# A change to a kernel

A Trainium2 kernel in raw Bass. Each change is traced through the code before it is run; then its result is given, and at the end why.

## The inputs

From the reference program:

~~~python
D_MODEL = 1024
BATCH = 1
SEQ = 512
DEPTH = 1
CHUNK = 64
RET_HEADS = 4
RET_QK_DIM = 256
RET_V_DIM = 256
RET_QK = RET_HEADS * RET_QK_DIM
RET_V = RET_HEADS * RET_V_DIM
POOL_WINDOWS = (2, 4, 8, 16)
POOL_GROUPS = 4
POOL_GROUP_DIM = 256
POOL_WIDTH = POOL_GROUPS * POOL_GROUP_DIM
N_BRANCH = 2
IN_WIDTH = 2 * RET_QK + 2 * RET_V + POOL_WIDTH + N_BRANCH * D_MODEL
D_FF = 2816
ROPE_BASE = 10000.0
NORM_EPS = 1e-6
FFN_RES_WEIGHT = 0.5
D_MIX = D_MODEL
D_CONV = D_MIX // 2
CONV_GROUPS = 8
CONV_GROUP_DIM = D_CONV // CONV_GROUPS
CONV_WIDTH = 3
GDN_HEADS = 4
GDN_HEAD_DIM = (D_MIX - D_CONV) // GDN_HEADS
GDN_WIDTH = GDN_HEADS * GDN_HEAD_DIM
GDN_CONV_WIDTH = 4
GDN_CHUNK = 64
D_IN_PROJ = 3 * D_CONV + 4 * GDN_WIDTH + 2 * GDN_HEADS
_drawn_inputs = setup_inputs
def setup_inputs(seed=0):
    out = dict(first_inputs(seed))
    for name, value in second_inputs(seed + 1).items():
        if name != "x":
            out[name + "_2"] = value
    return out
def setup_inputs(seed=0):
    import zlib
    import numpy as np
    out = dict(_drawn_inputs(seed))
    spreads = {}
    factors = {'norm_ffn1': 3.792,
     'norm_mix': 2.679,
     'gate_bias': 8.0,
     'pool_scale': 4.948,
     'norm_ffn2': 5.662,
     'gdn_dt_bias_2': 64.0,
     'gdn_out_norm_2': 3.844,
     'ffn2_norm_2': 3.477,
     'gdn_A_log_2': 8.0}
    for name, (base, spread) in spreads.items():
        noise = np.random.default_rng([zlib.crc32(name.encode()), seed]).standard_normal(out[name].shape)
        drawn = base * np.exp(spread * noise) if base else spread * noise
        out[name] = __import__('jax').numpy.asarray(drawn.astype(out[name].dtype))
    for name, factor in factors.items():
        out[name] = (out[name] * factor).astype(out[name].dtype)
    return out
~~~

## The kernel

This version passes the check below. Parts that the changes do not touch are left out, as marked.

~~~python
from contextlib import ExitStack
import numpy as np
import concourse.bass as bass
from concourse import mybir
F32 = mybir.dt.float32
F32R = mybir.dt.float32r
ALU = mybir.AluOpType
ACT = mybir.ActivationFunctionType
P = 128
S = 512
D = 1024
KD = D // P
# ... lines 13 to 21 left out
HI_SLOTS = 4
# ... lines 23 to 25 left out
TILES = 8
NPLAIN = (2, 1, 1, 2)
PRE = ((), (0, 1, 2), (0, 1, 2), ())
# ... lines 29 to 74 left out
RAW, LO, LOADS, LOADED, FREED = {}, {}, [], {}, {}
_free = {slot: -1 for slot in range(BUFFERS)}
_times = {slot: 0 for slot in range(BUFFERS)}
def _take(name, load, slots=BUFFERS):
# ... lines 79 to 85 left out
    after, _free[slot] = _free[slot], NB
# ... lines 87 to 126 left out
ONCE = ("rows", "kk", "qk", "turnl", "turna", "ks", "qs", "vn", "su", "av", "turno", "kn", "ka", "lb", "qsum", "turnk", "turnv",
        "csum", "chi", "clo", "sqq", "kc", "ve", "exp", "lt", "at", "ya", "yb", "vnc", "oq", "osq", "ort", "oh", "csq", "crt",
# ... lines 129 to 168 left out
RING = {job: int(bank) for job, bank in zip([job for job in PE_ORDER if job[0] in BANKED and job not in
                                             [("ab", (part,)) for part in range(1, 4)]], BANKS)}
VEC = {}
NV = 0
# ... lines 173 to 198 left out
def build(nc, weights, x_t, vectors, const0, const1, const2, out):
    with ExitStack() as ctx:
# ... lines 201 to 211 left out
        at = 0
        h, at = sbuf_at("h", at, [KD, S])
        x_hi, at = sbuf_at("x_hi", at, [KD, S], F32R)
        x_lo, at = sbuf_at("x_lo", at, [KD, S], F32R)
        wide = 4 * TILES * P
        w_at = [at + i * wide for i in range(4)]
        at += 4 * wide
        w_hi, at = sbuf_at("w_hi", at, [HI_SLOTS, TILES * P], F32R)
        square_r, _ = sbuf_at("square_r", at, [2, S], F32R)
        square, at = sbuf_at("square", at, [2, S])
        sumsq, at = sbuf_at("sumsq", at, [S])
        root, at = sbuf_at("root", at, [8])
        inv, at = sbuf_at("inv", at, [8])
        rstd, at = sbuf_at("rstd", at, [S])
        vec, at = sbuf_at("vec", at, [NV])
        cst, at = sbuf_at("cst", at, [NC0])
        rtok, at = sbuf_at("rtok", at, [8])
        w_ab, at = sbuf_at("w_ab", at, [KD, 16], F32R)
        ones_r, at = sbuf_at("ones_r", at, [P], F32R)
        gain3, at = sbuf_at("gain3", at, [KD])
        arena = (at + 2047) // 2048 * 2048
# ... lines 233 to 243 left out
        xm_f, _ = sbuf_at("xm_f", a, [KD // 2, 4, S // 2])
# ... lines 245 to 264 left out
        p_raw, b = sbuf_at("p_raw", a, [2, PADP + S])
# ... lines 266 to 343 left out
        x_mixed = sem("x_mixed")
# ... lines 345 to 363 left out
        sq_summed = sem("sq_summed")
# ... lines 365 to 486 left out
        for name in (["norm0", "norm1"] + [f"ret{i}" for i in range(HEADS)] + ["norm2", "norm3", "norm3b",
# ... lines 488 to 490 left out
        for name in (["norm0", "norm1"] + [f"ret{i}" for i in range(HEADS)] + ["norm2", "norm3b", "norm3", "norm4",
# ... lines 492 to 494 left out
        for name in (["norm0", "norm1"] + [f"ret{i}" for i in range(HEADS)] + ["norm2", "norm3", "norm3b", "norm4",
# ... lines 496 to 509 left out
        def _(sp):
            def load(i):
                slot, after = LOADS[i]
                if after >= 0:
                    sp.wait_ge(block_done, after + 1)
# ... lines 515 to 535 left out
        def _(pe):
# ... lines 537 to 546 left out
            def dense(n, a, hi, lo, middle=None, tiles=None, at=3, later=None):
                take_block(n)
                take_bank(a)
                for k in range(KD):
                    if tiles:
                        pe.wait_ge(tiles, k + 1)
                    last = product(n, k, acc[a % 4][:, :], hi[:, k, :], lo[:, k, :], k == 0, k == KD - 1)
                    if k == at and middle:
                        middle()
                    if k == 4 and later:
                        later()
                last.then_inc(block_done, 1)
# ... lines 559 to 569 left out
            def split_sum(name, pair=None):
                pair = square_r if pair is None else pair
                if SPLIT[name] == 0:
                    pe.wait_ge(rounded, 1)
                pe.wait_ge(sum_lo, SPLIT[name] + 1)
                if SUM[name]:
                    pe.wait_ge(rooted, SUM[name])
                if name == "ret0":
                    pe.wait_ge(tok_copied, 1)
                if name == "norm5":
                    pe.wait_ge(factors, FACTOR["e_q"])
                pe.matmul(sums[:, :], ones_r[:, :], pair[:, 1, :], start=True, stop=False)
                pe.matmul(sums[:, :], ones_r[:, :], pair[:, 0, :], start=False, stop=True).then_inc(summed, 1)
# ... lines 583 to 587 left out
            def operands(i, k):
                even, odd = 2 * k, 2 * k + 1
                if i == P1:
                    return x_hi[:, even, t1], x_lo[:, even, t1]
                if i == P2:
                    return x_hi[:, odd, t1], x_lo[:, odd, t1]
                if i == P3:
                    return x_hi[:, odd, t2], x_lo[:, odd, t2]
# ... lines 596 to 631 left out
            def plain_first(f, n, a):
                r = FFN_NORM[f]
                for k in range(KD):
# ... lines 635 to 640 left out
                    last = product(n, k, acc[0], x_hi[:, k, :], x_lo[:, k, :], k == 0, k == KD - 1)
                last.then_inc(block_done, 1)
                dense(n + 1, a + 1, x_hi, x_lo, middle=(lambda: split_sum(f"norm{r}")) if f else None,
                      at={1: 2, 2: 1, 3: 4}.get(f, 0))
                def second_sum():
                    if f == 0:
                        split_sum("norm0")
                    if f == 2:
                        pe.wait_ge(h_chain, 1)
                        split_sum("norm3b", square2_r)
                dense(n + 2, a + 2, x_hi, x_lo, middle=second_sum, at=0 if f else 3)
                dense(n + 3, a + 3, x_hi, x_lo)
# ... lines 653 to 676 left out
            def ffn(f):
                for p in range(2):
                    drain = OUT0[f"ffn{f}_in{p}"]
                    for i, (d, n0, plain) in enumerate(doubles(f, p)):
                        if plain and i == 0:
                            plain_first(f, n0, drain)
                        elif plain:
                            for b in range(4):
                                dense(n0 + b, drain + b, x_hi, x_lo)
# ... lines 686 to 689 left out
            def last_sum(t):
                if t == 0:
                    pe.wait_ge(rooted, SUM["norm5"] + 1)
                    pe.wait_ge(sq_summed, 7 * KD - 1)
# ... lines 694 to 723 left out
            def gated_mix(phase, hi, lo):
                first, out0 = FIRST[phase], OUT0[phase]
                for j, (kind, m) in enumerate(GATED):
                    if kind == "gate":
                        if phase == "ret_up" and m == 0:
                            tail = f"ret{HEADS - 1}"
                            dense(first, out0, x_hi, x_lo, middle=lambda: split_sum(tail), at=4)
                        else:
                            dense(first + j, out0 + j, x_hi, x_lo)
                    else:
                        if m == 0 and phase == "pool_up":
                            pe.wait_ge(drained, OUT0["pool_mix"] + 8)
                        dense(first + j, out0 + j, hi, lo, tiles=mix_done if m == 0 and phase == "ret_up" else None)
            emptied = {}
            ring = [acc[2], acc[3]] + mixb
            def take(job, semaphore, value):
                at = RING[job]
                if at in emptied:
                    pe.wait_ge(*emptied[at])
                elif at < 2:
                    pe.wait_ge(drained, OUT0["gdn"])
                emptied[at] = (semaphore, value)
                return ring[at]
            def piece(i):
# ... lines 748 to 751 left out
                if j < MIX2:
                    o, kk, last_kk = j, k, KD - 1
                    hi, lo = x_hi[:, k, :], x_lo[:, k, :]
# ... lines 755 to 768 left out
            def norm_four(i):
                split_sum("norm4")
            def token_four(i):
                token_turn("norm4")
            def ab(part):
# ... lines 774 to 778 left out
                for k in (2 * part, 2 * part + 1):
                    pe.matmul(bank[0:16, :], w_ab[:, k, :], x_hi[:, k, :], start=k == 0, stop=False)
                    last = pe.matmul(bank[0:16, :], w_ab[:, k, :], x_lo[:, k, :], start=False, stop=k == KD - 1)
# ... lines 782 to 898 left out
                for hd in range(HEADS):
                    last = pe.matmul(bank[:, hd * P:(hd + 1) * P], chunk(y_inv_t, c)[:, hd, :], v_tk[:, c, hd, :],
                                     start=True, stop=True)
                last.then_inc(vn_done, 1)
            def state_update(c):
                bank = take(("su", (c,)), state_done, c + 1)
                pe.wait_ge(vn_copied, c + 1)
                pe.wait_ge(k_dec, c + 1)
                for hd in range(HEADS):
                    last = pe.matmul(bank[:, hd * P:(hd + 1) * P], k_tk[:, c, hd, :], v_tk[:, c, hd, :],
                                     start=True, stop=True)
                last.then_inc(su_done, 1)
            def values_out(c):
                bank = take(("av", (c,)), o_done, c + 1)
                pe.wait_ge(vn_copied, c + 1)
                pe.wait_ge(at_copied, c + 1)
                for hd in range(HEADS):
                    last = pe.matmul(bank[:, hd * P:(hd + 1) * P], chunk(decay_a, c)[:, hd, :], v_tk[:, c, hd, :],
                                     start=True, stop=True)
                last.then_inc(o_sum_done, 1)
            def turn_o(c):
                bank = take(("turno", (c,)), o_gated, c + 1)
                pe.wait_ge(o_normed, c + 1)
                turn(bank, level_mp, c).then_inc(o_turned, 1)
            def conv_sum(i):
                bank = take(("csum", (i,)), c_mean, i + 1)
                pe.wait_ge(c_rest, i + 1)
                pe.wait_ge(group_done, 1)
                pe.matmul(bank[:, :], group_r[:, :], c_gate_r[:, i % 2, :], start=True, stop=False)
                pe.matmul(bank[:, :], group_r[:, :], square_r[:, i % 2, :], start=False, stop=True).then_inc(spread, 1)
            stages = dict(d=piece, norm=norm_four, tok=token_four, ab=ab, turnab=turn_ab, cum=cum, qsum=q_sum,
                          turnk=turn_k, turnv=turn_v, rows=rows, kk=key_products, qk=query_products, turnl=turn_l,
                          turna=turn_a, turnx=turn_x, first=first, second=second, ks=key_state, qs=query_state,
                          vn=new_values, su=state_update, av=values_out, turno=turn_o, csum=conv_sum)
            pe.wait_ge(cleared, 1)
            for i in range(IDLE):
                pe.matmul(sums[:, :], f_gate[:, 0, 0:P], f_gate[:, 1, :], start=True, stop=True)
            ffn(0)
            n, a = FIRST["pool_in"], OUT0["pool_in"]
            for k in range(KD):
                pe.wait_ge(x_done, KD + k + 1)
                if k == 0:
                    take_block(n)
# ... lines 942 to 950 stand in the diff
                n, a = FIRST[("v", "v2")[half]], OUT0[("v", "v2")[half]]
                for part in range(4):
                    b = n + part
                    take_block(b)
                    for kk in range(2):
                        k = 2 * part + kk
                        w = slice(kk * S, (kk + 1) * S)
                        for t in range(NT):
                            x = slice(t * P, (t + 1) * P)
                            if k == 0:
                                take_bank(a + t)
                            pe.matmul(acc[t][:, :], x_hi[:, k, x], w_hi[:, b % HI_SLOTS, w], start=k == 0, stop=False)
                            pe.matmul(acc[t][:, :], x_lo[:, k, x], w_hi[:, b % HI_SLOTS, w], start=False, stop=False)
                            last = pe.matmul(acc[t][:, :], x_hi[:, k, x], w_lo[LO[b]][:, w], start=False,
                                             stop=k == KD - 1)
                            if k == KD - 1 and t < NT - 1:
                                last.then_inc(v_bank, 1)
                    last.then_inc(block_done, 1)
            values(0)
            for j in range(4):
                dense(FIRST["pool_in2"] + j, OUT0["pool_in2"] + j, x_hi, x_lo)
            values(1)
            n, a = FIRST["pool_mix"], OUT0["pool_mix"]
            for g in range(4):
                pe.wait_ge(pooled_done, 2 * g + 2)
                take_block(n + g)
                for m in range(2):
                    take_bank(a + 2 * g + m)
                    for k in range(2):
                        last = product(n + g, 2 * k + m, acc[(a + 2 * g + m) % 4][:, :],
                                       pooled_hi[:, 2 * g + k, :], pooled_lo[:, 2 * g + k, :], k == 0, k == 1)
                last.then_inc(block_done, 1)
            gated_mix("pool_up", mix_hi, mix_lo)
            n, a = FIRST["heads"], OUT0["heads"]
            for hd in range(HEADS):
                b, o = n + 6 * hd, a + 6 * hd
                for j in range(2):
                    dense(b + j, o + j, x_hi, x_lo)
                if hd:
                    split_sum(f"ret{hd - 1}")
                for j in range(2, 5):
                    dense(b + j, o + j, x_hi, x_lo)
                def scores(i):
# ... lines 994 to 1008 left out
                dense(b + 5, o + 5, x_hi, x_lo, middle=early_scores, later=later_scores, at=0)
# ... lines 1010 to 1057 left out
        def _(act):
# ... lines 1059 to 1074 left out
            def square_of(r, m):
                i = KD * r + m
                if i >= 2:
                    act.wait_ge(sq_summed, i - 1)
# ... lines 1079 to 1086 left out
            def early_round(f, m):
                if m and m % 2 == 0 and m // 2 - 1 in PRE[f]:
                    round_mixed(f, m // 2 - 1)
            def residual(r, m, ready):
# ... lines 1091 to 1095 left out
                act.activation(x_hi[:, m, :], h[:, m, :], ACT.Copy, scale=gain_of(r, m)).then_inc(x_hi_done, 1)
# ... lines 1097 to 1103 left out
            def last_tile():
                m = KD - 1
                act.wait_ge(sq_summed, 7 * KD - 2)
# ... lines 1107 to 1129 left out
            def round_norm(r):
                round_sum(f"norm{r}", sumsq[:, :], sq_summed, KD * (r + 1))
# ... lines 1132 to 1192 left out
            def ffn(f):
                after = [1, 3, 4, 6][f]
                for p in range(2):
# ... lines 1196 to 1218 left out
                    for u in range(2 * HALVES[p]):
# ... lines 1220 to 1223 left out
                        if p:
                            for m in range(KD):
                                if OUT_END[p][m] // 8 == u:
                                    if after == 6 and m == KD - 1:
                                        last_tile()
                                    else:
                                        residual(after, m, (h_added, 16 * f + 8 + m + 1))
                                        if after == 3:
# ... lines 1232 to 1266 left out
            for i, (begin, end) in enumerate(X_PARTS):
                act.wait_ge(x_loaded[i], 16)
                for m in range(begin, end):
                    act.activation(x_hi[:, m, :], h[:, m, :], ACT.Copy, scale=vcol("norm_ffn1", m)).then_inc(x_hi_done, 1)
# ... lines 1271 to 1274 left out
            for m in range(KD):
                if m >= 4:
                    act.wait_ge(sq_summed, m - 3)
# ... lines 1278 to 1288 left out
            for j in range(16):
                split(n + j + LEAD)
                if j == 0:
                    round_norm(1)
                    take_root("norm1", 1.0 / D, rstd[:, :])
# ... lines 1294 to 1463 left out
            stages = dict(w=split_next, nhi=norm_round, nroot=norm_root, abc=ab_copy, abx=ab_functions,
                          cumx=cum_functions, left=left_exp, grp=group_round, sg=silu, ka=key_diagonal, sqq=square_q, rk=key_root,
                          kc=key_copy, exp=decay_exp, at=scores_turned, vnc=new_copy, tp=first_tap,
# ... lines 1467 to 1472 left out
            def mixed_square(m):
                act.wait_ge(sq_summed, KD * 5 + m - 1)
                act.activation(square[:, m % 2, :], h[:, m, :], ACT.Square).then_inc(sq_done, 1)
            for m in range(KD):
                act.wait_ge(drained, a + m + 1)
                act.activation(x_hi[:, m, :], h[:, m, :], ACT.Copy, scale=vcol("ffn2_norm_2", m)).then_inc(x_hi_done, 1)
# ... lines 1479 to 1488 left out
        def _(dve):
# ... lines 1490 to 1525 left out
                if n + 1 in DOUBLE_AT and DOUBLE_AT[n + 1][1] == P1:
                    weight_sum(DOUBLE_AT[n + 1][0], "s3")
                if n in DOUBLE_AT:
                    d, i = DOUBLE_AT[n]
                    if i in (P1, P2, P7):
                        weight_sum(d, {P1: "s2", P2: "s4", P7: "s1"}[i])
            def prepare(n):
                before(n)
                split(n)
            def mix_tokens(f, j):
                r = FFN_NORM[f]
                even, odd = gain_of(r, 2 * j), gain_of(r, 2 * j + 1)
                dve.wait_ge(b22_done, 4 * f + j + 1)
                dve.scalar_tensor_tensor(xm_f[:, j, U3, :], h[:, 2 * j, t2], even, xm_f[:, j, U3, :], ALU.mult,
                                         ALU.subtract).then_inc(x_mixed, 1)
                dve.tensor_tensor(xm_f[:, j, U1, :], h[:, 2 * j, t1], h[:, 2 * j, t2], ALU.subtract)
                dve.wait_ge(x_mixed, 12 * f + 3 * j + 1)
                dve.scalar_tensor_tensor(xm_f[:, j, T2, :], h[:, 2 * j, t1], even, xm_f[:, j, U3, :], ALU.mult,
                                         ALU.subtract).then_inc(x_mixed, 1)
                dve.wait_ge(x_mixed, 12 * f + 3 * j + 2)
                dve.scalar_tensor_tensor(xm_f[:, j, U4, :], h[:, 2 * j + 1, t1], odd, xm_f[:, j, T2, :], ALU.mult,
                                         ALU.subtract).then_inc(x_mixed, 1)
            def mixed_rest(f, j):
                dve.wait_ge(xm_hi_done, 4 * f + j + 1)
                dve.tensor_tensor(xm_lo[:, j, T2:U1, :], xm_f[:, j, T2:U1, :], xm_hi[:, j, T2:U1, :].bitcast(F32), ALU.subtract)
                dve.scalar_tensor_tensor(xm_lo[:, j, U1, :], xm_f[:, j, U1, :], gain_of(FFN_NORM[f], 2 * j),
                                         xm_hi[:, j, U1, :].bitcast(F32), ALU.mult, ALU.subtract).then_inc(xm_done, 1)
            def add_square(r, m):
                i = KD * r + m
                dve.wait_ge(sq_done, i + 1)
                if m == 0:
                    dve.wait_ge(summed, SUM[f"norm{r}"])
                    dve.tensor_copy(sumsq[:, :], square[:, 0, :]).then_inc(sq_summed, 1)
                else:
                    dve.wait_ge(sq_summed, i)
                    dve.tensor_tensor(sumsq[:, :], sumsq[:, :], square[:, m % 2, :], ALU.add).then_inc(sq_summed, 1)
                if r == 3:
                    dve.wait_ge(sq2_done, m + 1)
                    if m == 0:
                        dve.tensor_copy(sumsq2[:, :], square2[:, 0, :]).then_inc(sq2_summed, 1)
                    else:
                        dve.wait_ge(sq2_summed, m)
                        dve.tensor_tensor(sumsq2[:, :], sumsq2[:, :], square2[:, m % 2, :], ALU.add).then_inc(sq2_summed, 1)
# ... lines 1569 to 1575 stand in the diff
                dve.scalar_tensor_tensor(x_lo[:, m, :], h[:, m, :], gain_of(r, m), x_hi[:, m, :].bitcast(F32),
                                         ALU.mult, ALU.subtract).then_inc(x_done, 1)
            def add_tile(f, p, m):
                out0 = OUT0[f"ffn{f}_out{p}"]
                end, value = tile_end(f, p, m)
                if f == 2 and p == 0:
                    dve.scalar_tensor_tensor(h[:, m, :], h[:, m, :], vcol("norm_final", m), r_one[:, :], ALU.mult,
                                             ALU.mult).then_inc(h_final, 1)
                dve.wait_ge(END[end], value)
                dve.scalar_tensor_tensor(f_tmp[:, m % 2, :], acc[m % 4], 0.5, rstd[:, :], ALU.mult,
                                         ALU.mult).then_inc(drained, 1)
                if f == 2 and p == 0:
                    dve.wait_ge(h_final, m + 1)
                dve.wait_ge(drained, out0 + m + 1)
                dve.tensor_tensor(h[:, m, :], h[:, m, :], f_tmp[:, m % 2, :], ALU.add).then_inc(h_added, 1)
            def rest_sum(name, whole, pair=None):
                pair = square_r if pair is None else pair
                dve.wait_ge(sum_hi, SPLIT[name] + 1)
                dve.tensor_tensor(pair[:, 0, :], whole, pair[:, 1, :].bitcast(F32), ALU.subtract).then_inc(sum_lo, 1)
            def rest_norm(r):
                rest_sum(f"norm{r}", sumsq[:, :])
            def add_ret(hd):
                dve.wait_ge(ret_copied, 2 * hd + 2)
                dve.tensor_tensor(square[:, 0, :], square[:, 0, :], square[:, 1, :], ALU.add).then_inc(ret_normed, 1)
            def rest_ret(hd):
                dve.wait_ge(ret_normed, 3 * hd + 1)
                rest_sum(f"ret{hd}", square[:, 0, :])
            def last_tile():
                m, a = KD - 1, OUT0["ffn3_out1"] + KD - 1
                def evacuate_half(t):
                    half = slice(t * S // 2, (t + 1) * S // 2)
                    dve.wait_ge(tail_pe, TAIL_PE["done", t])
                    step(dve.scalar_tensor_tensor(f_tmp[:, m % 2, half], acc[(a + t) % 4][:, half], 0.5, rstd[:, half],
                                                  ALU.mult, ALU.mult))
                    dve.tensor_tensor(h[:, m, half], h[:, m, half], f_tmp[:, m % 2, half], ALU.add).then_inc(tail_dve, 1)
                def inverse(t):
                    dve.wait_ge(tail_act, TAIL_ACT["root", t])
                    dve.reciprocal(inv[:, 2 * t:2 * t + 2], root[:, 2 * t:2 * t + 2]).then_inc(tail_dve, 1)
                def scaled(t, tiles):
                    half = slice(t * S // 2, (t + 1) * S // 2)
                    dve.wait_ge(tail_pe, TAIL_PE["spread", t])
                    for i in tiles:
                        dve.wait_ge(y_scaled, i + 1 if i < m else KD + t)
# ... lines 1619 to 1656 left out
            def plain_first(f, d, n0, a):
# ... lines 1658 to 1670 left out
                if f:
                    mixed_rest(f, 0)
                else:
                    mix_tokens(f, 0)
                gate_plain(d, n0 + 2, a, 1)
                mix_tokens(f, 2 if f else 1)
                prepare(n0 + 5)
                mixed_rest(f, 1 if f else 0)
                up_plain(d, n0 + 3, a, 1)
            def plain_next(f, d, n0, a):
                prepare(n0 + 2)
                mix_tokens(f, 3 if f else 2)
                gate_plain(d, n0, a, 0)
                hidden_rest(d - 1)
                prepare(n0 + 3)
                mixed_rest(f, 2 if f else 1)
                if f == 0:
                    mix_tokens(f, 3)
                up_plain(d, n0 + 1, a, 0)
                prepare(n0 + 4)
                gate_plain(d, n0 + 2, a, 1)
                mixed_rest(f, 3 if f else 2)
                prepare(n0 + 5)
                up_plain(d, n0 + 3, a, 1)
                if f == 0:
                    mixed_rest(f, 3)
            def plain_only(f, d, n0, a):
                r = FFN_NORM[f]
                mix_tokens(f, 3)
                rest_norm(r)
                if f == 2:
                    rest_sum("norm3b", sumsq2[:, :], square2_r)
                prepare(n0 + 2)
                if f == 2:
                    chained_mean()
                prepare(n0 + 3)
                if f == 2:
                    chained_sum()
                before(n0 + 4)
                if f != 2:
                    split(n0 + 4)
                invert_root("norm3b" if f == 2 else f"norm{r}", rstd[:, :])
                gate_plain(d, n0, a, 0)
# ... lines 1714 to 1720 stand in the diff
                up_plain(d, n0 + 3, a, 1)
            def ffn(f):
                after = [1, 3, 4, 6][f]
                for p in range(2):
                    for i, (d, n0, plain) in enumerate(doubles(f, p)):
                        a = OUT0[f"ffn{f}_in{p}"] + 4 * i
                        if plain:
                            (plain_next if i else plain_first if NPLAIN[f] == 2 else plain_only)(f, d, n0, a)
                            continue
                        before(n0 + P2)
                        if i and d - 1 in SEVEN:
                            hidden(d - 1)
                        split(n0 + P2)
                        prepare(n0 + P7)
                        if d - 1 in SEVEN:
                            dve.wait_ge(hid_done, HID_COUNT[d - 1] - 1)
                        dve.wait_ge(f_acted, 2 * d + 1)
                        dve.wait_ge(block_done, n0 + P6 + 1)
                        dve.tensor_tensor(f_gate[:, :, t2], r_b, f_s[:, :, :], ALU.subtract).then_inc(quad, 1)
                        prepare(n0 + P5)
                        dve.wait_ge(block_done, n0 + P2 + 1)
                        dve.tensor_tensor(f_gate[:, :, t1], r_a, rstd[:, :].unsqueeze(1).to_broadcast([P, 2, S])[:, :, t1],
                                          ALU.mult).then_inc(quad, 1)
                        prepare(n0 + P4)
                        dve.wait_ge(block_done, n0 + P7 + 1)
                        dve.tensor_tensor(f_up[:, :, t2], r_b, f_s[:, :, :], ALU.subtract).then_inc(quad, 1)
                        if i:
                            hidden_rest(d - 1)
                        prepare(n0 + P3)
                        dve.wait_ge(block_done, n0 + P5 + 1)
                        dve.wait_ge(quad, made(d, "u3"))
                        dve.tensor_tensor(f_up[:, :, t2], f_up[:, :, t2], r_c, ALU.subtract).then_inc(quad, 1)
                        prepare(n0 + 7)
                        dve.wait_ge(block_done, n0 + P4 + 1)
                        dve.tensor_tensor(f_up[:, :, t1], r_b, f_s[:, :, :], ALU.subtract).then_inc(quad, 1)
                        prepare(n0 + 8)
                        dve.wait_ge(block_done, n0 + P3 + 1)
                        dve.wait_ge(quad, made(d, "u2"))
                        dve.tensor_tensor(f_gate[:, :, t2], r_c, f_gate[:, :, t2], ALU.subtract).then_inc(quad, 1)
                        dve.wait_ge(quad, made(d, "c12"))
                        dve.tensor_tensor(f_gate[:, :, t2], f_gate[:, :, t2],
                                          rstd[:, :].unsqueeze(1).to_broadcast([P, 2, S])[:, :, t2],
                                          ALU.mult).then_inc(quad, 1)
                    first = FIRST[f"ffn{f}_out{p}"]
                    for u in range(2 * HALVES[p]):
                        prepare(first + u + LEAD)
                        if u == 0:
                            hidden(d)
                        if u == 1:
                            hidden_rest(d)
                            if f == 2 and p == 0:
                                invert_root("norm3", r_one[:, :])
                        for m in range(KD):
                            if OUT_END[p][m] // 8 != u:
                                continue
                            if f == 3 and p == 1 and m == KD - 1:
                                last_tile()
                                continue
                            add_tile(f, p, m)
                            if p and after != 6:
# ... lines 1781 to 1788 stand in the diff
                    if phase == "ret_up" and j == 0:
                        add_ret(HEADS - 1)
                        rest_ret(HEADS - 1)
                    split(first + j + LEAD)
                    if phase == "ret_up" and j == 0:
                        ret_tail_inverse(HEADS - 1)
                    dve.wait_ge(block_done, first + j + 1)
                    bank = acc[(out0 + j) % 4][:, :]
                    if kind == "gate":
                        if sig0 + m >= 2:
                            dve.wait_ge(m_sig_done, sig0 + m - 1)
                        if phase == "ret_up" and m < 2:
                            dve.wait_ge(g_ready, 2 * HEADS)
                        dve.tensor_tensor(m_tmp[:, m % 2, :], bank, rstd[:, :], ALU.mult).then_inc(drained, 1)
                        if phase == "ret_up" and m == 0:
                            ret_tail_norm(HEADS - 1)
                            ret_tail_split(HEADS - 1)
                        continue
                    dve.wait_ge(m_sig_done, sig0 + m + 1)
                    if phase == "pool_up":
                        dve.tensor_tensor(merged1[:, m, :], bank, m_sig[:, m % 2, :], ALU.mult).then_inc(drained, 1)
                    else:
                        dve.tensor_tensor(m_tmp[:, m % 2, :], bank, m_sig[:, m % 2, :], ALU.mult).then_inc(drained, 1)
                        dve.wait_ge(drained, out0 + j + 1)
                        dve.tensor_tensor(merged1[:, m, :], merged1[:, m, :], m_tmp[:, m % 2, :],
                                          ALU.add).then_inc(merged_sum, 1)
                        dve.wait_ge(merged_hi_done, m + 1)
                        dve.tensor_tensor(merged_lo[:, m, :], merged1[:, m, :], merged_hi[:, m, :].bitcast(F32),
                                          ALU.subtract).then_inc(merged_done, 1)
            def ret_tail_inverse(hd):
                invert_root(f"ret{hd}", sumsq[:, :])
            def ret_tail_norm(hd):
                for e in range(2):
                    dve.tensor_tensor(r_raw[:, e, :], r_raw[:, e, :], sumsq[:, :], ALU.mult).then_inc(ret_normed, 1)
            def ret_tail_split(hd):
                for e in range(2):
                    j = 2 * hd + e
                    dve.wait_ge(mix_hi_done, KD + j + 1)
                    dve.tensor_tensor(mix_lo[:, j, :], r_raw[:, e, :], mix_hi[:, j, :].bitcast(F32),
                                      ALU.subtract).then_inc(mix_done, 1)
            dve.memset(f_gate[:, :, :], 0.0).then_inc(cleared, 1)
            dve.wait_ge(w_split_begun, 1)
# ... lines 1831 to 1841 left out
            for m in range(KD):
                dve.wait_ge(sq_done, m + 1)
                pair = square if m % 4 < 2 else square2
                if m == 0:
                    dve.tensor_copy(sumsq[:, :], pair[:, 0, :]).then_inc(sq_summed, 1)
                else:
                    dve.wait_ge(sq_summed, m)
                    dve.tensor_tensor(sumsq[:, :], sumsq[:, :], pair[:, m % 2, :], ALU.add).then_inc(sq_summed, 1)
# ... lines 1850 to 1857 left out
            for b in range(16):
# ... lines 1859 to 1861 left out
                if b == 0:
                    rest_norm(1)
                    split(n + 1 + LEAD)
                    invert_root("norm1", rstd[:, :])
# ... lines 1866 to 1943 left out
            for m in range(KD):
# ... lines 1945 to 1949 left out
                add_square(2, m)
# ... lines 1951 to 2208 left out
                dve.wait_ge(c_normed, 2 * i + 1)
                dve.scalar_tensor_tensor(c_y[:, i % 2, :], c_y[:, i % 2, :], vcol("conv_out_norm_2", i),
                                         c_gate[:, i % 2, :], ALU.mult, ALU.mult).then_inc(c_normed, 1)
            def conv_lo(i):
                dve.wait_ge(c_hi, i + 1)
                for lane in range(LANES):
                    dve.wait_ge(y_step[lane], LEVELS + 1)
                    dve.wait_ge(x_copied[lane], LEVELS)
                dve.tensor_tensor(final_lo[:, 3 - i, :], c_y[:, i % 2, :], final_hi[:, i, :].bitcast(F32),
                                  ALU.subtract).then_inc(c_split, 1)
            stages = dict(w=split_next, nlo=norm_rest, ninv=norm_inverse, nsq=norm_square, tinv=four_token_inverse, abi=ab_inputs, logd=log_decay, left=left,
                          nk=key_scale, eq=query_eps, ev=evacuate, taps=taps, mg=merge, rows=rows, ld=lower, kn=diagonal, lb=lower_scale, la=scores,
                          yi=first_inverse, ysub=next_inverse, ve=value_scale, r=read_state, st=new_state, oa=out_add,
                          om=out_mean, on=out_norm, og=out_gate, ol=out_lo, ct=conv_taps, clo=conv_rest, cmean=conv_mean,
                          cinv=conv_inverse, cn=conv_norm, cl=conv_lo, pm=level, lt=pair_lower, xr=inverse_side, ya=inverse_even, yb=inverse_odd)
            dve.wait_ge(zeroed, 2)
            for stage, args in DVE_ORDER:
                stages[stage](*args)
            n, a = FIRST["mix2_out"], OUT0["mix2_out"]
            for m in range(KD):
                if m % 2 == 0:
                    dve.wait_ge(half_done, 4 + m // 2 + 1)
                else:
                    dve.wait_ge(block_done, n + m // 2 + 1)
                dve.tensor_tensor(h[:, m, :], acc[(a + m) % 4][:, :], h[:, m, :], ALU.add).then_inc(drained, 1)
                if m:
                    rest_of(5, m - 1)
                if m % 2 == 0 and m < KD - 2:
                    prepare(n + m // 2 + LEAD)
            rest_of(5, KD - 1)
            prepare(n + 3 + LEAD)
            ffn(3)
        @block.gpsimd
        def _(pool):
            step = counter(pool, pool_step)
            def add_square(r, m):
                i = KD * r + m
                pool.wait_ge(sq_done, i + 1)
                if m == 0:
                    if r:
                        pool.wait_ge(summed, SUM[f"norm{r}"] if r < 6 else len(SUM))
                    pool.tensor_copy(sumsq[:, :], square[:, 0, :]).then_inc(sq_summed, 1)
                else:
# ... lines 2252 to 2261 stand in the diff
                        pool.wait_ge(tail_act, TAIL_ACT["copy", t])
                        for m in POOL_LAST:
# ... lines 2264 to 2269 stand in the diff
            pool.dma_start(k1c[:, :], const1).then_inc(k1_loaded, 16)
            pool.wait_ge(zeroed, 1)
            for j in range(8):
                g, u = j // 2, j % 2
                pool.wait_ge(drained, OUT0[("pool_in", "pool_in2")[j // 4]] + j % 4 + 1)
                src, width, to = p_raw[:, u, :], 1, 0
                while width < POOL[g]:
                    step(pool.tensor_tensor(p_sum[:, to, PADP:], src[:, PADP:], src[:, PADP - width:PADP + S - width],
                                            ALU.add))
                    src, width, to = p_sum[:, to, :], 2 * width, 1 - to
                if j >= 2:
                    pool.wait_ge(pooled_done, j - 1)
                step(pool.tensor_scalar(p_out[:, u, :], src[:, PADP:], 1.0 / POOL[g], None, ALU.mult))
                step(pool.tensor_tensor(p_out[:, u, 0:PADP], src[:, PADP:2 * PADP],
                                        cst[:, C_EDGE + g * PADP:C_EDGE + (g + 1) * PADP], ALU.mult))
                pool.tensor_tensor(p_out[:, u, :], p_out[:, u, :], p_raw[:, u, PADP:],
                                   ALU.subtract).then_inc(pool_out_done, 1)
            a = OUT0["heads"]
            def ret_gate(hd):
                for e in range(2):
                    pool.wait_ge(ret_normed, 3 * hd + e + 2)
                    pool.tensor_tensor(r_raw[:, e, :], r_raw[:, e, :], silu_g[:, e, :], ALU.mult).then_inc(ret_gated, 1)
            for hd in range(HEADS):
                o = a + 6 * hd
                for pair in range(2):
                    pool.wait_ge(drained, o + 2 * pair + 1)
                    pool.tensor_tensor(qk[:, 2 * pair, :], rot[:, 0, :], rot[:, 1, :], ALU.subtract).then_inc(rotated, 1)
                    pool.wait_ge(drained, o + 2 * pair + 2)
                    pool.tensor_tensor(qk[:, 2 * pair + 1, :], rot[:, 2, :], rot[:, 3, :], ALU.add).then_inc(rotated, 1)
                if hd:
                    ret_gate(hd - 1)
                for e in range(2):
                    pool.wait_ge(m_sig_done, 8 + 2 * hd + e + 1)
                    pool.tensor_tensor(silu_g[:, e, :], m_tmp[:, e, :], m_sig[:, e, :], ALU.mult).then_inc(g_ready, 1)
# ... lines 2304 to 2309 stand in the diff
            a = OUT0["gdn"]
            def masked_inverse(lane, k):
                pool.wait_ge(y_step[lane], k + 1)
                pool.tensor_tensor(pair_of(pair_y, lane), pair_of(pair_v, lane), over_heads(C_SIDE + k * P),
                                  ALU.mult).then_inc(y_masked[lane], 1)
            def key_decay(c):
                pool.wait_ge(ab_act, 3)
                pool.wait_ge(k_copied, HEADS)
                pool.tensor_tensor(k_tk[:, c, :, :], k_tk[:, c, :, :], per_head("e_left", c), ALU.mult).then_inc(k_dec, 1)
            stages = dict(kd=key_decay, tm=masked_inverse)
            for stage, args in POOL_ORDER:
                stages[stage](*args)
            for m in range(KD):
                add_square(5, m)
            ffn(3)
def _blocks(w, order=None):
    k, m = w.shape
    return w.reshape(k // P, P, m // P, P).transpose(2, 1, 0, 3)
def _pad(b):
    out = np.zeros((b.shape[0], P, TILES, P), np.float32)
    out[:, :, :b.shape[2]] = b
    return out
def _ffn_blocks(w_in, w_out, plain):
    w_in, w_out = _blocks(w_in), _blocks(w_out)
    for p in range(2):
        k0, nk = 2 * HALVES[0] * p, 2 * HALVES[p]
        for a in range(k0, k0 + nk, 2):
            if a < 2 * plain:
                yield np.stack([w_in[a], w_in[KF + a], w_in[a + 1], w_in[KF + a + 1]])
                continue
            gate, up = (w_in[i:i + 2].transpose(1, 0, 2, 3)[None] for i in (a, KF + a))
            yield from (gate[:, :, :, 0::2], up[:, :, :, 0::2], up[:, :, :, 1::2], gate[:, :, :, 1::2])
        tiles = np.stack([w_out[m, :, k0 + k] for m, k in OUT_SEQ[p]])
        yield tiles.reshape(nk, TILES, P, P).transpose(0, 2, 1, 3)
def _gated(gates, up):
    return np.stack([(gates if kind == "gate" else up)[m] for kind, m in GATED])
def _weights(v):
    yield from _ffn_blocks(v["ffn1_w_in"][0], v["ffn1_w_out"][0], NPLAIN[0])
    w = _blocks(v["w_in"][0])
    q, k, g, p, gates = w[0:8], w[8:16], w[24:32], w[32:40], w[40:56]
    wv = v["w_in"][0][:, 2 * D:3 * D].reshape(4, 2, P, 2, S)
    wv = wv.transpose(3, 0, 2, 1, 4).reshape(8, P, TILES, P)
    yield from (p[:4], wv[:4], p[4:], wv[4:])
# ... lines 2353 to 2422 left out
~~~

## The check

Each version is built for the chip and then run in the instruction-level simulator with its race detector on. The run must end, and the outputs must be finite and agree with the reference within bounds. A version can fail by a data race, a semaphore race, a deadlock, NaN or inf, wrong values, a read of memory that it has not written, or a refusal by the build. The simulator fills memory that was never written with NaN and refuses most reads of bytes that still belong to an earlier tile.

## Change 1, to the kernel above

~~~diff
--- before.py
+++ after.py
@@ -942,9 +942,8 @@
                     take_bank(a)
                 last = product(n, k, acc[a % 4][:, :], x_hi[:, k, :], x_lo[:, k, :], k == 0, k == KD - 1)
             last.then_inc(block_done, 1)
-            split_sum("norm1")
             for j in range(1, 4):
-                dense(n + j, a + j, x_hi, x_lo)
+                dense(n + j, a + j, x_hi, x_lo, middle=(lambda: split_sum("norm1")) if j == 1 else None, at=0)
                 if j == 2:
                     token_turn("norm1")
             def values(half):
@@ -1569,7 +1568,7 @@
             def early_mix(f, m):
                 if m and m % 2 == 0 and m // 2 - 1 in PRE[f]:
                     mix_tokens(f, m // 2 - 1)
-                if m % 2 and m < KD - 1 and (m - 3) // 2 in PRE[f]:
+                if m % 2 and (m - 3) // 2 in PRE[f]:
                     mixed_rest(f, (m - 3) // 2)
             def rest_of(r, m):
                 dve.wait_ge(x_hi_done, KD * r + m + 1)
@@ -1714,7 +1713,6 @@
                 if f == 2:
                     split(n0 + 4)
                 up_plain(d, n0 + 1, a, 0)
-                mixed_rest(f, 2)
                 mixed_rest(f, 3)
                 gate_plain(d, n0 + 2, a, 1)
                 prepare(n0 + 5)
@@ -1781,8 +1779,7 @@
                                 if after == 3:
                                     early_mix(2, m)
                                 rest_of(after, m)
-                                if after == 3:
-                                    add_square(3, m)
+                                add_square(after, m)
             def gated_mix(phase, sig0):
                 first, out0 = FIRST[phase], OUT0[phase]
                 for j, (kind, m) in enumerate(GATED):
@@ -2252,10 +2249,9 @@
                     pool.wait_ge(sq_summed, i)
                     pool.tensor_tensor(sumsq[:, :], sumsq[:, :], square[:, m % 2, :], ALU.add).then_inc(sq_summed, 1)
             def ffn(f):
-                r = [1, 3, 4, 6][f]
-                if r != 3:
-                    for m in range(KD if f < 3 else KD - 1):
-                        add_square(r, m)
+                if f == 3:
+                    for m in range(KD - 1):
+                        add_square(6, m)
                 if f == 3:
                     for t in range(2):
                         half = slice(t * S // 2, (t + 1) * S // 2)
@@ -2264,6 +2260,7 @@
                             pool.wait_ge(y_scaled, m + 1)
                             pool.tensor_tensor(h[:, m, half], h[:, m, half], rstd[:, half], ALU.mult).then_inc(h_final, 1)
             ffn(0)
+            pool.wait_ge(sq_summed, KD * 2)
             pool.memset(p_raw[:, :, 0:PADP], 0.0)
             pool.memset(p_sum[:, :, 0:PADP], 0.0).then_inc(zeroed, 1)
             pool.wait_ge(summed, SUM["norm1"] + 1)
@@ -2304,6 +2301,7 @@
             ret_gate(HEADS - 1)
             ffn(1)
             ffn(2)
+            pool.wait_ge(sq_summed, KD * 5)
             pool.memset(c_raw[:, :, 0:4], 0.0).then_inc(zeroed, 1)
             pool.wait_ge(summed, SUM["norm4"] + 1)
             pool.dma_start(k2c[:, :], const2).then_inc(k2_loaded, 16)
~~~

### Trace

**Step 1. The diff, in order.**
- PE pool_in: `split_sum("norm1")` moves from between blocks n and n+1 to after k = 0 of block n+1. It touches `sums`, `square_r` and `summed`.
- DVE `early_mix`: `m < KD - 1` goes, so m = 7 may call `mixed_rest(f, 2)`. It touches `xm_lo` and `xm_done`.
- DVE `plain_only`: `mixed_rest(f, 2)` goes.
- DVE `ffn`: `add_square(after, m)` runs for every `after` reaching that line. It touches `sumsq` and `sq_summed`.
- Pool `ffn`: only r = 6 stays.
- Pool: new waits `sq_summed >= KD * 2` and `>= KD * 5`, each before a memset.

**Step 2. The moved split_sum.** Its waits are `sum_lo >= SPLIT["norm1"] + 1` and `rooted >= SUM["norm1"]`. The first comes from DVE at b == 0, `rest_norm(1)`, after ACT's `round_norm(1)` at j == 0. Could those now wait for PE to get further? PE must first pass `take_block(n + 1)` and `take_bank(a + 1)`.
- Weights: the out loop ends with `prepare(first + u + LEAD)`, which reaches n - 1 + LEAD. ACT's `split(n + j + LEAD)` at j = 0 precedes `round_norm(1)`. With any LEAD of at least 1, ACT's part of n+1 is issued before the norm. The DVE lines just before `rest_norm(1)` are left out. What is printed after it is `split(n + 1 + LEAD)`, which is a block beyond n+1.
- Bank a+1: its last user is an ffn0 out tile, drained by `add_tile` before the DVE reaches this loop.

After the sum, ACT takes the root, and DVE runs `invert_root` and drains block n. PE's k = 1..7 of block n+1 need only `x_hi`/`x_lo` and the weights already held. No cycle appears.

**Step 3. PSUM in the middle of a group.** Block n+1 accumulates in `acc[(a+1) % 4]` while `sums` gets its own start/stop group. By the Trainium skill's PSUM page, a first matmul clears written-bits over its own bank and the quadrants it writes. Does `sums` share a bank with `acc`? The declarations are left out, but `gated_mix` and `plain_first` already put `split_sum` between two k of a `dense`, over various `acc` banks, so nothing new is shared. Pool's const1 load waits for `summed >= SUM["norm1"] + 1`, which now comes no earlier in PE order than before.

**Step 4. early_mix by hand.** With `PRE[1]` = `PRE[2]` = (0, 1, 2):
- m = 1: (1-3)//2 = -1, no call.
- m = 2, 4, 6: `mix_tokens` for j = 0, 1, 2.
- m = 3, 5: `mixed_rest` for 0, 1.
- m = 7: (7-3)//2 = 2, now called.

`plain_only` serves exactly f = 1 and f = 2 (NPLAIN 1), and `PRE` is non-empty for exactly those. `plain_only` itself mixes only j = 3, so pairs 0..2 of f = 1 must come from an early call too, although that call line is left out. Each pair's rest is thus written once, and `xm_done` still counts 0, 1, 2, 3 in order.

**Step 5. Does m = 7 deadlock?** `mixed_rest(2, 2)` waits for `xm_hi_done >= 4*2 + 3 = 11`. ACT's `early_round(2, 6)` calls `round_mixed(2, 2)`, fed by DVE's `mix_tokens(2, 2)` at m = 6. DVE's `add_tile(.., 7)` has already issued its `h_added` increment, so even an ACT order with residual 7 first can proceed. `residual(3, 7)` reaches a square whose wait is `sq_summed >= i - 1` with i = 31, that is 30. DVE supplied 31 after m = 6. The wait is met.

**Step 6. Does the earlier `xm_lo[:, 2]` write land on live bytes?** The arena addresses are left out. For f = 2, `add_tile` waits for tile 7's `END` before this write; pairs 0 and 1 were written earlier still, and `xm_f` and `xm_hi` pair 2 at m = 6. The earlier reader of the same name, PE in ffn1's input products, finished before the out phase drained. For f = 1 the tile order at that loop is unseen. No printed alias conflicts, though this cannot be closed completely.

**Step 7. add_square on DVE for r = 1 and r = 4.** The line stands under `if p and after != 6`, so r = 6 stays on Pool and is not counted twice. Counts for r = 1 run as follows:
- m = 0: waits `sq_done >= 9` and `summed >= SUM["norm1"]`, then sq_summed becomes 9.
- m = 4: i = 12, waits `sq_summed >= 12` and gives 13.
- m = 7: waits 15 and gives 16.

For r = 4 the values go 33..40. These are the values Pool gave, with the same `summed` guard against norm0's or the norm3 sums' readers of `sumsq`. Operands are fp32 SBUF tensors, legal on VectorE. The skill's VectorE page warns that its drain does not make a same-engine read-after-write safe; `dve.wait_ge(sq_summed, i)` supplies the needed semaphore.

**Step 8. Does DVE now block ACT?** At r = 1, m, DVE has issued `h_added` and finished `rest_of` on `x_hi_done` before it waits for `sq_done`. ACT's `residual(1, m)` waits on `h_added`, and its square on `sq_summed >= i - 1`, meaning two squares back, already added. The lines of `residual` that issue the square are partly left out. The shape is the one r = 3 runs on this same DVE line, where it also waits on `sq2_done`. For r = 4 a DVE stage `nsq=norm_square` exists, whose body is left out. It cannot be read as the producer of `sq_done`; the printed producers of that semaphore are on ACT.

**Step 9. The waits removed from Pool.** The lost waits on other engines are `sq_done` to 16 and 40, and `summed` at m = 0. The replacements are `sq_summed >= 16` and `>= 40`. Those values need DVE's final adds, each after the same `sq_done` and `summed` waits, so the `p_raw` and `c_raw` memsets are held at least as long. The count 16 cannot be passed falsely: increments beyond it need later norms.

**Step 10. Pool's next add_square.** At r = 5, m = 0, Pool overwrites `sumsq` last written by DVE. It passed `sq_summed >= 40`, which keeps the increments by two engines ordered, and waits for `sq_done >= 41`, ACT's first mix2_out square, and for `summed >= SUM["norm5"]`, which follows norm4's readers. m = 1 waits for 41, Pool's own first add. At r = 2 the earlier writer was Pool and is now DVE, a simpler handoff. This closes.

**Step 11. Weighing.** No fault was found. The riskiest new access is the `xm_lo` pair 2 write at m = 7, closed for ffn2 by `dve.wait_ge(END[end], value)` and `dve.wait_ge(xm_hi_done, 4 * f + j + 1)`. The Pool memsets are closed by the new `sq_summed` waits. Residual doubt lies in unseen aliases and the unseen ACT order. The version is expected to pass.

Verdict before the run: it passes the check (chance of passing: 83 in 100).

### Result

The version passed the check.

## Why change 1 passed

A near version failed with a data race:

~~~text
RaceCondition: Single-core race (core 0)
WRITE(xm_f) without proper synchronization with prior op WRITE(p_raw) which is Pool instruction #5, but this WRITE is only synchronized with Pool instructions through #4.
Prior Instruction I-21411 :  PL Memset out=[dt.float32@p_raw_set:[[1056, 128], [528, 2], [1, 16]]] mode=Const constant=0 
[cut]
~~~

From that version to this one:

~~~diff
--- before.py
+++ after.py
@@ -2261,4 +2261,5 @@
                             pool.tensor_tensor(h[:, m, half], h[:, m, half], rstd[:, half], ALU.mult).then_inc(h_final, 1)
             ffn(0)
+            pool.wait_ge(sq_summed, KD * 2)
             pool.memset(p_raw[:, :, 0:PADP], 0.0)
             pool.memset(p_sum[:, :, 0:PADP], 0.0).then_inc(zeroed, 1)
@@ -2301,4 +2302,5 @@
             ffn(1)
             ffn(2)
+            pool.wait_ge(sq_summed, KD * 5)
             pool.memset(c_raw[:, :, 0:4], 0.0).then_inc(zeroed, 1)
             pool.wait_ge(summed, SUM["norm4"] + 1)
~~~

The place most easily broken is Pool's `pool.memset(p_raw[:, :, 0:PADP], 0.0)`. `p_raw` and `xm_f` are both placed at an offset called `a`, and the message reports a conflict between their writes, so their bytes overlap.

Before the change, `add_square(1, m)` stood ahead of that memset in Pool's queue and waited for `sq_done` up to 16. That incidentally kept Pool out of the arena until ffn0's output was done. The change moves those adds to DVE, so Pool's `ffn(0)` issues nothing.

The near version therefore lets the memset go with nothing ordering it against ffn0's mixing. The message names WRITE(xm_f) against the Pool Memset I-21411, WRITE(p_raw), with the write synchronized with Pool only through #4. The message does not name the instruction that writes `xm_f`: it may be `mix_tokens` on DVE in ffn0, or the unprinted producer behind `b22_done`, whose value `mix_tokens` reads from `xm_f[:, j, U3, :]`.

`pool.wait_ge(sq_summed, KD * 2)` restores the order. The count reaches 16 only when DVE finishes `add_square(1, 7)`, which follows ffn0's mixing in DVE's queue and the waits of its output tiles. The rule, from the message and the code: overlapping writes by two engines need a semaphore chain, and moving work off an engine takes its waits away. The second added wait holds back the `c_raw` memset in the same manner; the bytes that `c_raw` shares are not printed, and no run that leaves out only that wait is shown.

On a chip. No chip run of this version is shown, and a pass in the simulator leaves that open.

The trace in hindsight. The forecast was right. Step 9 decided it: it listed the `sq_done` waits Pool lost and matched them with `sq_summed >= 16` and `>= 40` before the memsets. It did not name the bytes at stake, the `xm_f`/`p_raw` overlap, and step 11 ranked the `xm_lo` write above it.

One sentence of step 10 is false, without effect on the forecast: at r = 2 the earlier writer of `sumsq` was already DVE, because `invert_root(f"ret{hd}", sumsq[:, :])` in DVE's `ret_tail_inverse` comes between norm1 and norm2.

Steps 2, 4, 6 and 8 rested partly on left-out lines: the DVE lines before `rest_norm(1)`, the f = 1 call of `early_mix`, the arena addresses, and the square in `residual`. The pass settles, for the simulator, step 6's doubt about the early `xm_lo` write and the unseen ACT order.

To carry over. When a reduction moves from one engine to another, look at the next write left on the old engine's queue: if its buffer shares bytes with the earlier phase and no wait left ahead of it covers that phase, the removed waits must be replaced, for instance by one on the moved work's completion.
